# A change to a kernel

A Trainium2 kernel in raw Bass. Each change is traced through the code before it is run; then its result is given, and at the end why.

## The inputs

From the reference program:

~~~python
D_MODEL = 2048
BATCH = 1
SEQ = 256
DEPTH = 1
MIX_WIDTH = D_MODEL
POOL_WIDTH = MIX_WIDTH // 2
POOL_WINDOWS = (2, 4, 8, 16)
POOL_GROUP = POOL_WIDTH // len(POOL_WINDOWS)
ATTN_WIDTH = MIX_WIDTH - POOL_WIDTH
HEAD_DIM = 128
N_HEADS = ATTN_WIDTH // HEAD_DIM
DILATED_PATTERNS = ((128, 1), (512, 4), (2048, 16))
MAX_WINDOW = max(w for w, _ in DILATED_PATTERNS)
Q_BLOCK = 128
IN_WIDTH = POOL_WIDTH + 3 * ATTN_WIDTH
D_FF = 4 * D_MODEL
NORM_EPS = 1e-6
N_BRANCH = 4
BRANCH_WIDTH = 512
EPS = 1e-6
N_MOD = 6
DA_HEADS = 4
DA_QK_DIM = 64
DA_V_DIM = 128
N_BUCKETS = 32
MAX_DISTANCE = 128
ML_HEADS = 4
ML_DIM = 128
ML_CONV = 4
GLA_HEADS = 4
GLA_DK = 64
GLA_DV = 128
GLA_RANK = 16
GLA_TAU = 16.0
CHUNK = 64
S5_CH = 16
S5_GROUPS = BRANCH_WIDTH // S5_CH
S5_STATE = 64
FFN_HIDDEN = -(-(8 * D_MODEL) // (3 * 256)) * 256
DA_QK_W = DA_HEADS * 2 * DA_QK_DIM
DA_V_W = DA_HEADS * DA_V_DIM
ML_W = ML_HEADS * ML_DIM
GLA_K_W = GLA_HEADS * GLA_DK
GLA_V_W = GLA_HEADS * GLA_DV
def setup_inputs(seed=0):
    out = dict(first_inputs(seed))
    for name, value in second_inputs(seed + 1).items():
        if name != "x":
            out[name + "_2"] = value
    return out
def setup_inputs(seed=0):
    import zlib
    import numpy as np
    out = dict(_drawn_inputs(seed))
    spreads = {}
    factors = {'ada_b_2': 3.315,
     'norm_g_2': 7.569,
     'gla_ba_2': 6.012,
     's5_a_re_2': 64.0,
     's5_a_im_2': 64.0,
     's5_log_dt_2': 64.0,
     's5_b_re_2': 64.0,
     's5_b_im_2': 64.0,
     's5_c_re_2': 64.0,
     's5_c_im_2': 64.0,
     's5_glu_b_2': 64.0,
     'b_gate_2': 36.443,
     'rel_bias_2': 7.784}
    for name, (base, spread) in spreads.items():
        noise = np.random.default_rng([zlib.crc32(name.encode()), seed]).standard_normal(out[name].shape)
        drawn = base * np.exp(spread * noise) if base else spread * noise
        out[name] = __import__('jax').numpy.asarray(drawn.astype(out[name].dtype))
    for name, factor in factors.items():
        out[name] = (out[name] * factor).astype(out[name].dtype)
    return out
~~~

## The kernel

This version passes the check below. Parts that the changes do not touch are left out, as marked.

~~~python
from contextlib import ExitStack
import numpy as np
import concourse.bass as bass
from concourse import mybir
F32 = mybir.dt.float32
F32R = mybir.dt.float32r
ALU = mybir.AluOpType
ACT = mybir.ActivationFunctionType
AX_X = mybir.AxisListType.X
P = 128
S = 256
D = 2048
# ... lines 13 to 17 left out
COLS = 512
FT = COLS // P
# ... lines 20 to 22 left out
UB = FT // UK
D_FF = 4 * D
FFN = 5632
MLP_SUPER = D_FF // COLS
# ... lines 27 to 41 left out
IN_ORDER = (2, 4, 6, 3, 5, 1, 0, 7)
# ... lines 43 to 73 left out
QUAD = 32
# ... lines 75 to 197 left out
a_out_psum a_out hid_sq hid_turned hid_hi hid_ready ada_used mod_summed mod_ready gates_ready d_scores
# ... lines 199 to 204 left out
def two_blocks(nc, a, consts, columns, x_by_dim, s5_in, s5_blocks, small_in, wide_in2, out):
# ... lines 206 to 208 left out
    sem = {n: ctx.enter_context(nc.semaphore(n)) for n in SEMS}
# ... lines 210 to 218 left out
    hid_hi = sb("hid_hi_part", [P, 2, FT, S], F32R)
    hid_lo = sb("hid_lo_part", [P, 2, FT, S], F32R)
# ... lines 221 to 264 left out
    def T(t, n=None):
        return arena[:, t, :] if n is None else arena[:, t:t + n, :]
    def flat(ap):
        return ap.rearrange("p a b -> p (a b)")
    ident = C("ident")
    def held(buf, u):
        return flat(buf[:, u]).rearrange("p (k n) -> p k n", k=UK)
# ... lines 272 to 274 left out
    def merged(n):
        return x[:, FT * n:FT * n + FT]
    GATES = 4 * 4
    gate_raw = flat(row_store[:])
    def merged_tok(n):
        return flat(merged(n)).rearrange("p (t d) -> p t d", t=TT)
    def rotation(t):
        return T((58, 16)[t % 2], 4), T((62, 20)[t % 2], 4)
    S5_B, S5_C = (66, 52), (44, 48)
    s_in, s_c = ((sem[n + "0"], sem[n + "1"]) for n in ("s_in", "s_c"))
    BU, ROT = (T(24, 4), T(28, 4)), (T(32, 4), T(36, 4))
    def turned_level(n):
        return (GLA_LEVELS + (0, P))[n]
    GLA_STEPS = len(GLA_LEVELS) + 2
    def head_guess(n):
        return T((66, 48)[n], 4)
    def span(t, off, n):
        return arena[:, :, :].rearrange("p a b -> p (a b)")[:, t * S + off:t * S + off + n]
    pool_bufs = [span(40, 2 * (POOL_PAD + S) * i, 2 * (POOL_PAD + S)).rearrange("p (a b) -> p a b", a=2) for i in range(2)]
    x_tok = flat(x[:, :, :]).rearrange("p (t d) -> p t d", t=TT)
    def tok(t, n):
        return span(t, 0, TT * n).rearrange("p (t d) -> p t d", t=TT)
# ... lines 297 to 302 stand in the diff
    wide = span(48, 0, D)
    QUADS = P // QUAD
    def by_block(tiles):
        return flat(tiles).rearrange("p (t f g b) -> p t f g b", t=TT, f=FT, g=QUADS)
    def by_feature(tiles):
        return tiles.rearrange("p f (t g b) -> p t f g b", t=TT, g=QUADS)
    def quad(q):
        return slice(q * QUAD, (q + 1) * QUAD)
    XT = 16
    HALF_D = D // 2
    def half(h):
        return slice(h * HALF_D, (h + 1) * HALF_D)
    IN2_TILE = (8, 0, 4, None, 12, 16, 20, 24, 28, 32, 36, 40)
    STAGGER = LEAD
    MIX_COL, NEXT_COL = (8, 1), (0, 9)
    SUM_X, SUM_MLP, SUM_MID, SUM_Y, SUM_MIX, SUM_FFN, SUM_POOL, SUM_HEADS = range(8)
    SUM_BRANCH = {1: SUM_POOL, 2: SUM_HEADS}
    def inverse(i, t):
        return tok_inv[:, TT * i + t:TT * i + t + 1]
# ... lines 322 to 334 left out
    def _(sp):
# ... lines 336 to 341 left out
        def load(R, j, src, cond=True):
# ... lines 343 to 361 left out
        first = slice(IN_ORDER[0] * COLS, (IN_ORDER[0] + 1) * COLS)
        sp.dma_start(w_raw[:, 0, 0], w_in[0, :, 0, first]).then_inc(sem["first_in"], 16)
        sp.dma_start(w_raw[:, 0, 1], w_in[0, :, 1, first]).then_inc(raw_landed[0], 16)
        load_x(1)
        for q in range(1, RAW):
            load(0, q, w_in[q, :, :, first], cond=False)
# ... lines 368 to 387 left out
        with sp.Fori(0, MLP_SUPER // 2 - 1) as i:
            ada_col = sp.snap(i * ADA_COLS + G_MLP * ADA_COLS)
            cols = [sp.snap(i * (2 * COLS) + (1 + par) * COLS) for par in range(2)]
            rows = [sp.snap(i * (2 * UB) + k) for k in range(2 * UB)]
            for j in range(4 * UA):
                par, u = j // (2 * UA), j % (2 * UA)
                ada(ADA_ONE, j, i + G_MLP, lambda _: bass.ds(ada_col, ADA_COLS))
                if u < UA:
                    load(R_MLP + 1 + 4 * i, j, w_up[u, :, :, bass.ds(cols[par], COLS)])
                else:
                    n, k = (u - UA) // UB, (u - UA) % UB
                    load(R_MLP + 1 + 4 * i, j, w_down[bass.ds(rows[UB * par + k], 1), :, :, n * COLS:(n + 1) * COLS]
                         .rearrange("a p k n -> (a p) k n"))
        for j in range(3 * UA):
            g = G_MLP + MLP_SUPER // 2 - 1
            ada(ADA_TAIL, j, g, ada_cols(g))
            if j < UA:
                load(R_IN2 - 3, j, w_up[j, :, :, (MLP_SUPER - 1) * COLS:])
            else:
                c, n, k = MLP_SUPER - 3 + j // UA, j % UA // UB, j % UB
# ... lines 408 to 448 left out
        R = R_FFN + 2 + 3 * (FFN_SUPER - 3)
# ... lines 450 to 467 left out
    def _(pe):
        def mm(o, w, r, start=True, stop=True):
            return nc.tensor.matmul(o, w, r, start=start, stop=stop, skip_group_check=True)
        def unit(R, j, s, hi, lo, k0, first, last, ftiles=FT):
            pe.wait_ge(sem["lo_ready"], R * 8 + (j + 1))
            slot = j % LEAD
            for f in range(ftiles):
                o = SETS[s][f // 2][:, (f % 2) * S:(f % 2 + 1) * S]
                cols = slice(f * P, (f + 1) * P)
                for k in range(UK):
                    mm(o, w_hi[:, slot, k, cols], hi[:, k0 + k], start=first and k == 0 and f % 2 == 0, stop=False)
# ... lines 479 to 481 left out
        def early_unit(j, s, last):
# ... lines 483 to 485 left out
            def high(k):
                for f in range(FT):
# ... lines 488 to 497 left out
            for f in range(FT):
# ... lines 499 to 502 left out
        def token_unit(R, j, s, hi, lo, k0, first, last):
            pe.wait_ge(sem["lo_ready"], R * 8 + (j + 1))
            slot = j % LEAD
            for k in range(UK):
                for t in range(TT):
                    o, rows = SETS[s][t][:], slice(t * P, (t + 1) * P)
                    mm(o, hi[:, k0 + k, rows], w_hi[:, slot, k, :], start=first and k == 0, stop=False)
# ... lines 510 to 512 left out
        def token_half(j, s, t, hi, lo, k0, first, last, keep=0):
            o, rows = SETS[s][t][:], slice(t * P, (t + 1) * P)
            wh, wl = (held(b, j) for b in (hid_hi, hid_lo)) if j < keep else (b[:, j % LEAD] for b in (w_hi, w_lo))
            for k in range(UK):
                mm(o, hi[:, k0 + k, rows], wh[:, k, :], start=first and k == 0, stop=False)
# ... lines 518 to 520 left out
        def chunk(R, j0, H, s, hi=hop_hi, lo=hop_lo, nu=UA, ftiles=FT, ready=None, between=None):
            pe.wait_ge(drained[s], H + 1)
            for q in range(nu):
# ... lines 524 to 526 left out
                if between:
                    between(j0 + q)
        def token_chunk(R, j0, H, s, hi=hop_hi, lo=hop_lo, nu=UA, ready=None, between=None):
            pe.wait_ge(drained[s], H + 1)
            for q in range(nu):
                if ready:
                    ready(q)
                token_unit(R, j0 + q, s, hi, lo, UK * q, q == 0, q == nu - 1)
                if between:
                    between(j0 + q)
        def wide_chunk(c, between):
            for q in range(UA):
# ... lines 539 to 542 left out
                wh, wl = (flat(w[:, q % LEAD]).rearrange("p (k n) -> p k n", k=WIDE_K) for w in (w_hi, w_lo))
                tiles = [(SETS[i % 2][f], k, slice(f * P, (f + 1) * P)) for f in range(2) for k in range(WIDE_K)]
                for o, k, cols in tiles:
                    mm(o[:], wh[:, k, cols], flat(hop[:, k0 + k]), start=k0 + k == 0, stop=False)
# ... lines 547 to 549 left out
                between(UA * c + q)
# ... lines 551 to 559 left out
        def turn_chunk(n, c, src, banks):
            for f in range(FT):
# ... lines 562 to 565 left out
        def turn_hidden(src, m, sig, count):
            pe.wait_ge(sig, count)
            pe.wait_ge(sem["hid_ready"], m)
            for f in range(FT):
# ... lines 570 to 572 left out
            i.then_inc(sem["hid_turned"], 1)
# ... lines 574 to 640 left out
        for p in range(1, 8):
            (token_chunk if IN_ORDER[p] >= 6 else chunk)(R_IN, UA * p, H_IN + p // 2, p % 2, between=first_mixer)
# ... lines 643 to 667 left out
                normed(1 if i == 0 else 2)(at)
            token_unit(R_OUT, j, i % 2, hop_hi, hop_lo, UK * q, at == 0, at == UG - 1)
            last_heads(j)
        def down(R, j0, H, s0, par, ready, between=None):
            pe.wait_ge(sem["hid_ready"], ready)
            for n in range(4):
                s = (s0 + n) % 2
                token_chunk(R, j0 + UB * n, H + (s0 + n) // 2, s, hid_hi[:, par], hid_lo[:, par], UB, between=between)
        def last_rows(q):
            if q == 3:
                pe.wait_ge(drained[1], H_MLP + 1)
                pe.wait_ge(sem["xT_ready"], TURNED[3] + 3)
                turn_chunk(3, 3, x_tok, (5, 6))
            normed(3)(q)
        def turn_at(at, m):
            def steps(u):
                if u == at:
                    turn_hidden(HID_TOK, m, sem["hid_sq"], m + 1)
            return steps
# ... lines 687 to 698 stand in the diff
            for b in range(STAGGER):
                if t == 1:
                    pe.wait_ge(sem["xT_ready"], KEPT[n] + b + 1)
                for k in range(2 * b, 2 * b + 2):
                    m = nc.tensor.transpose(PS[4 + b][:, (k % 2) * P:(k % 2 + 1) * P],
                                            src[:, t, k * P:(k + 1) * P], ident)
                m.then_inc(sem["x_turned"], 1)
        def turn_rest(n, c, src):
            pe.wait_ge(sem["rows_ready"], ROW_SETS[n] + c + 1)
            pe.wait_ge(sem["xT_ready"], KEPT[n] + STAGGER + 2 * (c - 1))
            turn_chunk(n, c, src, ((4, 5), (6, 7))[c % 2])
        def staggered_chunk(n, R, H, src, between=None):
            pe.wait_ge(drained[0], H + 1)
            for t in range(TT):
                for q in range(STAGGER):
                    if t == 0:
                        if q == 3:
                            turn_half(n, 1, src)
# ... lines 717 to 726 left out
        pe.wait_ge(sem["hid_ready"], MLP_SUPER)
        for n in range(2):
            token_chunk(R, 16 + UB * n, H + 3, n, hid_hi[:, 1], hid_lo[:, 1], UB)
        def tiled_down(R, j0, H, hi, lo, before_last=None):
# ... lines 731 to 744 left out
        tiled_down(R, 20, H + 4, hid_hi[:, 1], hid_lo[:, 1], lambda: turn_half(5, 0, SCALED_TOK))
# ... lines 746 to 797 left out
        for h in range(BR_HEADS):
# ... lines 799 to 801 left out
            else:
                token_chunk(R_IN2, UA * c, H_IN2 + IN2_SLOT[c] // 2, IN2_SLOT[c] % 2, between=attention_steps(h))
        def head_norm(n):
            pe.wait_ge(sem["hn_sq"], n + 1)
            for b in range(2):
                m = mm(PS[6 + b][:, :], ones[:], flat(T((34, 44)[n] + 2 * b, 2)))
# ... lines 808 to 840 left out
        for h in range(BR_HEADS):
# ... lines 842 to 844 left out
            else:
                token_chunk(R_IN2, UA * c, H_IN2 + IN2_SLOT[c] // 2, IN2_SLOT[c] % 2, between=mlstm_steps(h))
# ... lines 847 to 919 left out
        def last_steps(u):
            if u == 2:
                pe.wait_ge(sem["s_z"], 1)
                pe.wait_ge(sem["glu_in"], 16)
                glu = flat(T(8, 8)).rearrange("p (k n) -> p k n", k=4)
# ... lines 925 to 935 left out
        def turn_merged(n):
# ... lines 937 to 940 left out
            for f in range(FT):
# ... lines 942 to 945 left out
        for i in range(4):
            R, H = R_GATE + 5 * i, H_GATE + 4 * i
            steps = (gla_steps, s5_steps, lambda u: s5_steps(40 + u), last_steps)[i]
            for n in range(4):
# ... lines 950 to 955 left out
                if n == 0:
                    pe.wait_ge(sem["hid_ready"], i + (MLP_SUPER + 1))
                token_chunk(R, 10 * n + UA, H + n, 1, hid_hi[:, 0], hid_lo[:, 0], UB, between=steps)
# ... lines 959 to 962 left out
        for c in range(3):
            token_chunk(R_OUT2, UA * c, H_OUT2 + c // 2, c % 2, ready=merged_split if c == 0 else None)
# ... lines 965 to 975 left out
        base = MLP_SUPER + 4
        staggered_chunk(7, R_FFN, H_FFN, Y_TOK)
        token_chunk(R_FFN, UA, H_FFN, 1)
        def ffn_step(R, H, at, par, m, between=None):
            token_chunk(R, at, H, 0)
            token_chunk(R, at + UA, H, 1)
            down(R, at + 16, H + 1, 0, par, m + (base + 1), between=between)
        PAIRS = FFN_SUPER // 2 - 1
        with pe.Fori(0, PAIRS) as i:
            for par in range(2):
                ffn_step(R_FFN + 2 + 6 * i, H_FFN + 1 + 6 * i + 3 * par, 24 * par, par, 2 * i + par)
        R, H = R_FFN + 2 + 6 * PAIRS, H_FFN + 1 + 6 * PAIRS
# ... lines 988 to 993 left out
        ffn_step(R, H, 0, 0, 2 * PAIRS, between=last_groups)
        token_chunk(R, 24, H + 3, 0)
        token_chunk(R, 24 + UA, H + 3, 1, between=last_groups)
        down(R, 40, H + 4, 0, 1, 2 * PAIRS + 1 + (base + 1), between=last_groups)
        pe.wait_ge(sem["hid_ready"], base + FFN_SUPER)
        for n in range(2):
            token_chunk(R, 48 + UB * n, H + 6, n, hid_hi[:, 0], hid_lo[:, 0], UB)
        tiled_down(R, 52, H + 7, hid_hi[:, 0], hid_lo[:, 0])
    @block.scalar
    def _(act):
        def copy(o, i, scale=1.0):
            return nc.scalar.activation(o, i, ACT.Copy, scale=scale)
        def split(R, j, first=False, cols=COLS):
            act.wait_ge(raw_landed[j % RAW], (R * (8 // RAW) + j // RAW) * 16 + 16)
            if not first:
                act.wait_ge(sem["unit_done"], R * 8 + (j - LEAD + 1))
            copy(w_hi[:, j % LEAD, :, 0:cols], w_raw[:, j % RAW, :, 0:cols]).then_inc(sem["hi_ready"], 1)
        def held_split(R, j):
            act.wait_ge(raw_landed[j % RAW], (R * (8 // RAW) + j // RAW) * 16 + 16)
            copy(held(hid_hi, j), w_raw[:, j % RAW]).then_inc(sem["hi_ready"], 1)
        def halves(ap):
            return ap.rearrange("p (a b) -> p a b", a=2)
        def store_values(s, tile):
            for t in range(TT):
                m = copy(T(tile, 4)[:, :, t * P:(t + 1) * P], SETS[s][t][:].rearrange("p (h d) -> p h d", h=4))
# ... lines 1019 to 1021 left out
        def branch_hi(first, n, name):
            for k in range(first, first + n):
                copy(hop_hi[:, k], T(k), scale=vec(name, k % BRANCH_TILES)).then_inc(sem["hop_hi"], 1)
# ... lines 1025 to 1036 left out
        def evict_turned(n, c, banks, scale, bias=None):
            act.wait_ge(sem["x_turned"], TURNED[n] + c + 1)
            for f in range(FT):
                k = FT * c + f
                o, i = T(XT + k), PS[banks[f // 2]][:, (f % 2) * S:(f % 2 + 1) * S]
                if bias is None:
                    m = copy(o, i, scale=scale(k))
# ... lines 1044 to 1053 left out
        def hi_pair(n, b):
            act.wait_ge(sem["xT_ready"], TURNED[n] + b // 2 + 1)
            copy(hop_hi[:, 2 * b:2 * b + 2], T(XT + 2 * b, 2)).then_inc(sem["hop_hi"], 2)
        DT, MAG, THR, SIN, HALF = 0, 1, 2, 3, 4
        act.wait_ge(sem["cleared"], 1)
        copy(tok_guess[:, 0:1], ones[:, 0:1])
        act.wait_ge(sem["vec_in"], 16)
        for b in range(KT // 2):
# ... lines 1062 to 1064 left out
            for k in range(2 * b, 2 * b + 2):
                m = copy(hop_hi[:, k], T(XT + k), scale=vec("norm_mix_g", k))
            m.then_inc(sem["hop_hi"], 2)
            if b == 0:
                act.wait_ge(sem["first_in"], 16)
                copy(w_hi[:, 0, 0], w_raw[:, 0, 0]).then_inc(sem["first_hi"], 1)
                act.wait_ge(raw_landed[0], 16)
                act.wait_ge(sem["first_hi"], 1)
                copy(w_hi[:, 0, 1], w_raw[:, 0, 1]).then_inc(sem["hi_ready"], 1)
            else:
                split(R_IN, b, first=b < LEAD)
        def first_mixer(u):
# ... lines 1077 to 1085 left out
            if u == 17:
                act.wait_ge(sem["bias_psum"], 1)
                copy(span(32, 0, 384)[0:BR_HEADS, :], PS[4][0:BR_HEADS, 0:384]).then_inc(sem["bias_copied"], 1)
# ... lines 1089 to 1097 left out
            for h in range(HEADS):
# ... lines 1099 to 1105 left out
                if u == SCORES_AT[h] + TURN_LATER:
# ... lines 1107 to 1109 left out
                    copy(span(49, CW * (h % 4), CW), PS[6][:, 0:CW]).then_inc(sem["a_probsT"], 1)
                if h < HEADS // 2 and u == SCORES_AT[h] + TURN_LATER + 1:
                    act.wait_ge(sem["a_out_psum"], h + 1)
                    copy(T(8 + h), PS[7][:, 0:S]).then_inc(sem["a_out"], 1)
            for i, first in enumerate((0, 2)):
                if u == (57, 59)[i]:
                    for g, bank in zip(POOL_ORDER[first:first + 2], ((4, 5), (6, 7))[i]):
# ... lines 1117 to 1132 left out
        for j in range(4 * UA):
# ... lines 1134 to 1138 left out
            if j in (2, 3):
                act.wait_ge(sem["a_out_psum"], HEADS // 2 + j - 1)
                copy(T(8 + 2 * j, 2), halves(PS[(7, 5)[j - 2]][:])).then_inc(sem["a_out"], 1)
            if j == 2:
                branch_guess(1)
            if j == 3:
                act.wait_ge(sem["a_out"], HEADS // 2 + 2)
                branch_hi(12, 4, "attn_out_norm_g")
                squares(2, 1, 8)
            if j == 9:
                branch_guess(2)
            for c in range(3):
                if j == OUT_LAST[c] + 1:
                    i = OUT_GROUPS.index((c, 1))
                    act.wait_ge(drained[i % 2], out_evicted(i))
                    token_square(SUM_MLP, c, x_tok, 40)
                if j == OUT_LAST[c] + 3:
                    evict_turned(3, c, (5, 6), lambda k: vec("norm_mlp_g", k))
            b = j - 3 * UA
            if 0 <= b < 6:
                act.wait_ge(sem["unit_done"], R_OUT * 8 + 3 * UA + b + 1)
# ... lines 1160 to 1173 stand in the diff
        for j in range(UA):
            split(R_MLP, j + LEAD)
            if j == 0:
                act.wait_ge(drained[1], H_MLP + 1)
                token_square(SUM_MLP, 3, x_tok, 40).then_inc(sem["tok_sums"], 1)
            if j == 2:
                evict_turned(3, 3, (5, 6), lambda k: vec("norm_mlp_g", k))
                hi_pair(3, 6)
                hi_pair(3, 7)
            if j == 5:
# ... lines 1184 to 1194 stand in the diff
                    hidden_relu(0, H_MLP + 5 * i + 3, 2 * i + 2)
        def both_squares():
            act.wait_ge(drained[0], H_IN2)
            act.wait_ge(sem["s_spilled"], 16 * S5_TILES)
            token_square(SUM_MID, 0, x_tok, 16)
            act.wait_ge(sem["half_gained"], 1)
            return token_square(SUM_Y, 0, Y_TOK, 20)
        def half_square(n, t, spare):
            k = 2 * t + n - 2
            cols = part(n)
            act.wait_ge(sem["half_added"], k + 1)
            nc.scalar.activation(span(spare, 0, COLS), x_tok[:, t, cols], ACT.Square, accum_out=sums[:, SUM_MID, t, n:n + 1])
            act.wait_ge(sem["half_gained"], 2 + k + 1)
            return nc.scalar.activation(span(spare + 2, 0, COLS), Y_TOK[:, t, cols], ACT.Square,
                                        accum_out=sums[:, SUM_Y, t, n:n + 1])
        def pair_guess(k, t):
            act.wait_ge(sem["tok_var"], k)
            cols = slice(TT * SUM_MID + t, TT * SUM_Y + t + 1, TT)
            inverse_root(tok_guess[:, cols], tok_var[:, cols]).then_inc(sem["tok_guess"], 1)
        def hi_half(n, t, b):
            cols = slice(t * P, (t + 1) * P)
            act.wait_ge(sem["xT_ready"], KEPT[n] + STAGGER * t + b + 1)
            copy(hop_hi[:, 2 * b:2 * b + 2, cols], T(XT + 2 * b, 2)[:, :, cols]).then_inc(sem["hop_hi"], 1)
        def act_rest_pair(n, c, gain, shift):
            act.wait_ge(sem["x_turned"], TURNED[n] + 2 * STAGGER + c - 1)
            act.wait_ge(sem["xT_ready"], KEPT[n] + 2 * STAGGER + 2 * (c - 2))
            for f in range(2):
                k = FT * c + f
                m = nc.scalar.activation(T(XT + k), PS[(4, 6)[c % 2]][:, f * S:(f + 1) * S],
                                         ACT.Identity, scale=gain[:, k:k + 1], bias=mod[:, shift * KT + k:shift * KT + k + 1])
            m.then_inc(sem["xT_ready"], 1)
        def hi_rest(n, b):
            act.wait_ge(sem["xT_ready"], KEPT[n] + 2 * STAGGER + b - 4 + 1)
# ... lines 1228 to 1235 stand in the diff
                both_squares()
        def act_turned_half(n, t, b, gain, shift):
            act.wait_ge(sem["x_turned"], TURNED[n] + STAGGER * t + b + 1)
            act.wait_ge(sem["xT_ready"], KEPT[n] + STAGGER * t + b)
            for k in range(2 * b, 2 * b + 2):
                m = nc.scalar.activation(T(XT + k)[:, t * P:(t + 1) * P], PS[4 + b][:, (k % 2) * P:(k % 2 + 1) * P], ACT.Identity,
                                         scale=gain[:, k:k + 1], bias=mod[:, shift * KT + k:shift * KT + k + 1])
            m.then_inc(sem["xT_ready"], 1)
        act.wait_ge(drained[1], H_IN2)
        token_square(SUM_MID, 1, x_tok, 24)
        held_split(R_IN2, 0)
        act.wait_ge(sem["half_gained"], 2)
        token_square(SUM_Y, 1, Y_TOK, 28)
        half_square(2, 0, 4)
        half_square(3, 0, 8).then_inc(sem["tok_sums"], 1)
        pair_guess(3, 0)
        split(R_IN2, 1)
        act_turned_half(5, 0, 0, gain5, 0)
# ... lines 1254 to 1267 left out
        def projection_unit(c, q):
# ... lines 1269 to 1273 left out
            if ahead[0] == 3:
                copy(small(w_hi, slot), small(w_raw, slot)).then_inc(sem["hi_ready"], 2)
            else:
                copy(w_hi[:, slot], w_raw[:, slot]).then_inc(sem["hi_ready"], 1)
        def wide_lo(c, q):
# ... lines 1279 to 1282 left out
            for f in range(2):
                m = copy(T(IN2_TILE[c] + 2 * half_chunk + f), SETS[(IN2_SLOT[c] + half_chunk) % 2][f][:, S:2 * S])
            m.then_inc(sem["wide_lo"], 1)
        for c in range(4):
            for q in range(SMALL_UNITS if c == 3 else UA):
# ... lines 1288 to 1294 left out
                if (c, q) == (1, 6):
                    act.wait_ge(sem["gain_turned"], 1)
                    copy(gain_rows[32:32 + KT, :], PS[4][32:32 + KT, 0:P]).then_inc(sem["gain_rows"], 1)
# ... lines 1298 to 1300 left out
        copy(gate_rows[:, 0, :], narrow[0:BR_HEADS, 0:S])
        copy(gate_rows[:, 1, :], narrow[32:32 + BR_HEADS, 0:S])
        copy(gla_a, narrow[64:64 + GLA_RANK, 0:S]).then_inc(drained[1], 1)
# ... lines 1304 to 1306 left out
        for h in range(BR_HEADS):
            c = 4 + h
            for q in range(UA):
# ... lines 1310 to 1319 left out
                if q == 4 and h == 3:
                    act.wait_ge(sem["m_BT"], 1)
                    copy(BT[:].rearrange("p a b -> p (a b)"), PS[7][:, CW:CW + TT * BR_HEADS]).then_inc(sem["m_rows"], 1)
                if q == 5:
                    act.wait_ge(sem["d_probsT_psum"], h + 1)
                    copy(span(37, CW, CW), PS[7][:, 0:CW]).then_inc(sem["d_probsT"], 1)
                if q == 6:
                    act.wait_ge(sem["d_out_psum"], h + 1)
                    copy(T(h), PS[6][:, S:2 * S]).then_inc(sem["d_out"], 1)
# ... lines 1329 to 1335 left out
        def seed_bias(g):
            act.wait_ge(drained[0], H_GATE + g + 1)
            act.wait_ge(sem["gate_rows_in"], 16 * (g + 1))
            for t in range(TT):
                m = copy(SETS[0][t][:], gate_raw)
# ... lines 1341 to 1347 left out
        for h in range(BR_HEADS):
            c = 8 + h
            for q in range(UA):
# ... lines 1351 to 1373 left out
                if q == 6:
                    act.wait_ge(sem["m_ST_psum"], h + 1)
                    copy(span(52, CW, CW), PS[7][:, 0:CW]).then_inc(sem["m_ST"], 1)
# ... lines 1377 to 1382 left out
        def gla_steps(u):
# ... lines 1384 to 1387 left out
            if u == 34:
# ... lines 1389 to 1393 left out
                for par in range(2):
                    m = copy(x_att[:, par], halves(PS[4 + par][:, 0:2 * P]))
                m.then_inc(sem["g_x_copied"], 1)
            if u == 36:
                act.wait_ge(sem["hid_ready"], MLP_SUPER + 1)
                act.wait_ge(sem["g_out_psum"], 1)
                for b in range(2):
                    m = copy(T(2 * b, 2), halves(PS[6 + b][:]), scale=GLA_SCALE)
# ... lines 1402 to 1408 left out
        def s5_evict(t, part):
# ... lines 1410 to 1415 left out
            for b in range(2):
                m = copy(BU[part][:, 2 * b:2 * b + 2], halves(PS[4 + b][:]))
# ... lines 1418 to 1436 left out
        for i in range(4):
            source = (0, 4, 0, 24)[i]
            for j in range(40):
                split(R_GATE + 5 * i, j + LEAD)
                if j == (4 if i == 3 else 0):
# ... lines 1442 to 1444 left out
                    copy(hid_hi[:, 0], T(source, FT)).then_inc(sem["op_hi"], 1)
                if (i, j) == (0, 37):
                    s5_evict(0, 0)
                if j % 10 == 7:
# ... lines 1449 to 1452 left out
                    else:
                        if (i, n) == (1, 0):
                            act.wait_ge(sem["hid_ready"], MLP_SUPER + 2)
                        else:
                            act.wait_ge(sem["sig_free"], 4 * (i - 1) + n)
                        o = T(4, FT)
                    for t in range(TT):
                        m = nc.scalar.activation(flat(o)[:, t * COLS:(t + 1) * COLS], SETS[0][t][:], ACT.Sigmoid)
# ... lines 1461 to 1464 left out
                if i == 3 and j in (13, 23, 33):
                    n = j // 10 - 1
                    act.wait_ge(sem["merged_turned"], n + 1)
                    act.wait_ge(sem["hid_ready"], MLP_SUPER + 4)
                    for b in range(2):
                        m = copy(T(16 + FT * n + 2 * b, 2), halves(PS[5 + b][:]))
                    m.then_inc(sem["merged_kept"], 1)
                b = j - 31
                if i == 3 and 0 <= b < 6:
                    act.wait_ge(sem["unit_done"], (R_GATE + 15) * 8 + 30 + b + 1)
                    act.wait_ge(sem["merged_kept"], b // 2 + 1)
                    copy(hop_hi[:, UK * b:UK * b + UK], T(16 + UK * b, UK)).then_inc(sem["merged_hi"], 1)
# ... lines 1477 to 1483 left out
        for j in range(4 * UA - LEAD):
            split(R_OUT2, j + LEAD)
            if j == 2:
                act.wait_ge(sem["merged_turned"], 4)
                for b in range(2):
                    copy(hop_hi[:, 12 + 2 * b:14 + 2 * b], halves(PS[5 + b][:])).then_inc(sem["merged_hi"], 1)
# ... lines 1490 to 1507 left out
        mix_square(3, 1, span(69, 0, COLS)).then_inc(sem["mix_read"], 1)
        row_guess(7, MIX_COL[1])
        act_turned_half(7, 0, 0, gain7, 3)
        hi_half(7, 0, 0)
        act_turned_half(7, 0, 1, gain7, 3)
        hi_half(7, 0, 1)
        act_turned_half(7, 0, 2, gain7, 3)
        hi_half(7, 0, 2)
        split(R_FFN, 2)
        act.wait_ge(sem["res_ready"], 3)
        row_square(1, 0, 24)
        hi_half(7, 0, 3)
        act.wait_ge(sem["res_ready"], 4)
        row_square(1, 1, 28).then_inc(sem["tok_sums"], 1)
        split(R_FFN, 3)
        row_guess(8, NEXT_COL[1])
        for b in (0, 2):
            act_turned_half(7, 1, b, gain7, 3)
# ... lines 1526 to 1532 stand in the diff
                m = nc.scalar.activation(SILU_TOK[:, t], SETS[0][t][:], ACT.Silu)
            m.then_inc(drained[0], 1)
        for j in range(2 * UA):
            split(R_FFN, j + LEAD)
            if 1 <= j <= 2:
                hi_rest(7, 2 * j + 3)
            if j < 2:
                act_rest_pair(7, j + 2, gain7, 3)
                hi_rest(7, 2 * j + 4)
            if j == 7:
                silu()
        PAIRS = FFN_SUPER // 2 - 1
        with act.Fori(0, PAIRS) as i:
            for j in range(48):
                split(R_FFN + 2 + 6 * i, j + LEAD)
                if j % 24 == 9:
                    product_hi(j // 24, 2 * i + (MLP_SUPER + j // 24))
                if j % 24 == 7:
                    silu()
        R, m = R_FFN + 2 + 6 * PAIRS, 2 * PAIRS + MLP_SUPER
        for j in range(48):
# ... lines 1554 to 1558 left out
            if j == 44:
                hidden_hi(0, m + 2)
            if j == 42:
                act.wait_ge(sem["gain_turned"], 2)
                copy(gain_rows[64:64 + KT, :], PS[4][64:64 + KT, 0:P]).then_inc(sem["gain_rows"], 1)
# ... lines 1564 to 1578 left out
    def _(dve):
        V = nc.vector
# ... lines 1581 to 1587 left out
        def split(R, j, cols=COLS):
            dve.wait_ge(sem["hi_ready"], R * 8 + (j + 1))
            V.tensor_tensor(w_lo[:, j % LEAD, :, 0:cols], w_raw[:, j % RAW, :, 0:cols],
                            w_hi[:, j % LEAD, :, 0:cols].bitcast(F32), ALU.subtract).then_inc(sem["lo_ready"], 1)
        def held_split(R, j):
            dve.wait_ge(sem["hi_ready"], R * 8 + (j + 1))
            V.tensor_tensor(held(hid_lo, j), w_raw[:, j % RAW], held(hid_hi, j).bitcast(F32), ALU.subtract).then_inc(sem["lo_ready"], 1)
# ... lines 1595 to 1614 left out
        def branch_lo(first, n, name):
            for k in range(first, first + n):
                i = HOP[1] + (k + BRANCH_TILES // 2) % BRANCH_TILES if k < BRANCH_TILES else HOP[2] + k - BRANCH_TILES
                dve.wait_ge(sem["hop_hi"], i + 1)
                stt(hop_lo[:, k], T(k), vec(name, k % BRANCH_TILES), hop_hi[:, k].bitcast(F32),
                    ALU.mult, ALU.subtract).then_inc(sem["hop_ready"], 1)
# ... lines 1621 to 1634 left out
        def lo_pair(n, b):
            dve.wait_ge(sem["hop_hi"], HOP[n] + 2 * (b + 1))
            V.tensor_tensor(hop_lo[:, 2 * b:2 * b + 2], T(XT + 2 * b, 2), hop_hi[:, 2 * b:2 * b + 2].bitcast(F32),
                            ALU.subtract).then_inc(sem["hop_ready"], 2)
# ... lines 1639 to 1649 left out
        for b in range(KT // 2):
            dve.wait_ge(sem["hop_hi"], 2 * (b + 1))
            for k in range(2 * b, 2 * b + 2):
                m = stt(hop_lo[:, k], T(XT + k), vec("norm_mix_g", k), hop_hi[:, k].bitcast(F32), ALU.mult, ALU.subtract)
# ... lines 1654 to 1659 left out
        def negative_lambda():
            dve.wait_ge(sem["exps_ready"], 1)
            then(V.tensor_tensor(lam_s[:, 4:5], lam_s[:, 3:4], lam_s[:, 2:3], ALU.subtract))
# ... lines 1663 to 1725 left out
        def pool_end(g):
# ... lines 1727 to 1730 left out
            stt(u, total[:, :, POOL_PAD:], 1.0 / POOL_WINDOWS[g], u, ALU.mult, ALU.subtract).then_inc(sem["pooled"], 1)
# ... lines 1732 to 1766 left out
        def s5_factor():
            for o, p0, p1, op in ((FRE, (RE, are), (IM, aim), ALU.add), (FIM, (IM, are), (RE, aim), ALU.subtract)):
# ... lines 1769 to 1772 left out
        def s5_outputs():
# ... lines 1774 to 1780 left out
            then(V.tensor_tensor(s5c[0][:], s5c[0][:], by_im[0], ALU.subtract))
            then(stt(s5c[1][:], s5c[1][:], -1.0, by_im[1], ALU.mult, ALU.subtract))
        def s5_powers(levels):
            for l in levels:
# ... lines 1785 to 1792 left out
                then(V.tensor_tensor(c1, c1, v(T0), ALU.subtract))
# ... lines 1794 to 1852 left out
                lo_pair(3, j - 3 * UA)
        def hidden_lo(par, m):
            dve.wait_ge(sem["hid_hi"], m + 1)
            for b in range(2):
                i = V.tensor_tensor(hid_lo[:, par, 2 * b:2 * b + 2], halves(PS[5 + b][:]),
                                    hid_hi[:, par, 2 * b:2 * b + 2].bitcast(F32), ALU.subtract)
            i.then_inc(sem["hid_ready"], 1)
        def down_ends(R, j, j0, s0, at):
            q = j - j0
            if 0 <= q < 4 * UB and q % UB == UB - 1:
                n = q // UB
                add_tokens(R, j, (s0 + n) % 2, at, n)
        for j in range(UA):
            split(R_MLP, j + LEAD)
            if j == 3:
                lo_pair(3, 6)
                lo_pair(3, 7)
            if j == 4:
                token_variance(2, SUM_MLP, sem["tok_sums"], 2)
# ... lines 1872 to 1886 stand in the diff
        dve.wait_ge(sem["mod_ready"], G_MLP + MLP_SUPER // 2 - 1)
        then(stt(gain5, mod[:, KT:2 * KT], 1.0, vec("norm_g_2", 0, KT), ALU.add, ALU.mult))
        V.tensor_tensor(gain6, mod[:, 2 * KT:3 * KT], vec("norm_g_2", KT, KT), ALU.mult).then_inc(sem["gain_ready"], 1)
        dve.wait_ge(sem["gain_ready"], 1)
        dve.wait_ge(sem["wide_in"], 16)
        def turned_half(n, t, b, gain, shift):
            dve.wait_ge(sem["x_turned"], TURNED[n] + STAGGER * t + b + 1)
            dve.wait_ge(sem["xT_ready"], KEPT[n] + STAGGER * t + b)
            for k in range(2 * b, 2 * b + 2):
                m = V.tensor_scalar(T(XT + k)[:, t * P:(t + 1) * P], PS[4 + b][:, (k % 2) * P:(k % 2 + 1) * P],
                                    gain[:, k:k + 1], mod[:, shift * KT + k:shift * KT + k + 1], ALU.mult, ALU.add)
            m.then_inc(sem["xT_ready"], 1)
        def rest_pair(n, c, gain, shift):
            dve.wait_ge(sem["xT_ready"], KEPT[n] + 2 * STAGGER + 2 * (c - 2) + 1)
            for f in range(2):
                k = FT * c + 2 + f
                m = V.tensor_scalar(T(XT + k), PS[(5, 7)[c % 2]][:, f * S:(f + 1) * S],
                                    gain[:, k:k + 1], mod[:, shift * KT + k:shift * KT + k + 1], ALU.mult, ALU.add)
            m.then_inc(sem["xT_ready"], 1)
        def lo_half(n, t, b):
            cols = slice(t * P, (t + 1) * P)
            dve.wait_ge(sem["hop_hi"], HOP[n] + STAGGER * t + b + 1)
            V.tensor_tensor(hop_lo[:, 2 * b:2 * b + 2, cols], T(XT + 2 * b, 2)[:, :, cols],
                            hop_hi[:, 2 * b:2 * b + 2, cols].bitcast(F32), ALU.subtract).then_inc(sem["hop_ready"], 1)
        def gained(t, n):
            return V.tensor_tensor(Y_TOK[:, t, part(n)], x_tok[:, t, part(n)], wide[:, part(n)], ALU.mult)
        for j in range(3 * UA - LEAD):
# ... lines 1914 to 1920 stand in the diff
                partial_sums(G_MLP + MLP_SUPER // 2 - 1)
            if j in (17, 19):
                n = j // 19
                dve.wait_ge(drained[n], H_IN2)
                for t in range(TT):
                    m = gained(t, n)
                m.then_inc(sem["half_gained"], 1)
        def last_part(n, t):
            k = 2 * t + n - 2
            if t == 0:
                dve.wait_ge(sem["half_done"], n - 1)
            else:
                dve.wait_ge(sem["unit_done"], (R_MLP + 29) * 8 + 20 + UB * (n - 1))
            V.tensor_tensor(x_tok[:, t, part(n)], SETS[n % 2][t][:], x_tok[:, t, part(n)], ALU.add).then_inc(sem["half_added"], 1)
            dve.wait_ge(sem["half_added"], k + 1)
            gained(t, n).then_inc(sem["half_gained"], 1)
            if t == 1:
                dve.sem_inc(drained[n % 2], 1)
        def pair_variance(k, t):
# ... lines 1940 to 1982 left out
        def projection_unit(c, q):
# ... lines 1984 to 1986 left out
            if ahead[0] == 3:
                V.tensor_tensor(small(w_lo, slot), small(w_raw, slot), small(w_hi, slot).bitcast(F32),
                                ALU.subtract).then_inc(sem["lo_ready"], 2)
            else:
                V.tensor_tensor(w_lo[:, slot], w_raw[:, slot], w_hi[:, slot].bitcast(F32), ALU.subtract).then_inc(sem["lo_ready"], 1)
# ... lines 1992 to 2055 left out
        for h in range(BR_HEADS):
            for q in range(UA):
# ... lines 2058 to 2067 left out
                if h == 1 and q == 4:
                    dve.wait_ge(sem["m_log"], 1)
                    then(stt(soft, z, 0.0, soft, ALU.min, ALU.subtract))
                    then(V.tensor_tensor_scan(b, ones[0:rows, 0:1].to_broadcast([rows, S]), soft, 0.0, ALU.mult, ALU.add))
                    stt(a_row, ig, gate_b[:, 0:1], b, ALU.add, ALU.subtract).then_inc(sem["m_rows"], 1)
        def mlstm_weights(h):
# ... lines 2074 to 2087 left out
            stt(st[:, 0, 4:6], st[:, 0, 0:2], -1.0, BT[:, :, h], ALU.mult, ALU.subtract).then_inc(sem["m_A"], 1)
# ... lines 2089 to 2105 left out
        def level_args(level):
# ... lines 2107 to 2111 left out
            for t in range(2):
                V.tensor_tensor(to[:, 0, t], now[:, t], start[:, t].to_broadcast([P, nb, level]), ALU.subtract)
                m = V.tensor_tensor(to[:, 1, t], end[:, t].to_broadcast([P, nb, level]), now[:, t], ALU.subtract)
            m.then_inc(sem["g_arg"], 1)
        for h in range(BR_HEADS):
            for q in range(UA):
# ... lines 2118 to 2133 left out
                if h == 2 and q == 5:
                    dve.wait_ge(sem["g_log"], 1)
                    dve.wait_ge(sem["m_conv"], 1)
                    then(stt(la, la, 0.0, T(10, 2), ALU.min, ALU.subtract))
# ... lines 2138 to 2159 left out
        def gla_steps(u):
# ... lines 2161 to 2163 left out
            if u % 4 == 3 and n < GLA_STEPS - 1:
# ... lines 2165 to 2167 left out
                accs = [span(48 + 2 * par, 0, 512).rearrange("p (a b) -> p a b", a=4) for par in range(2)]
                tmps = [span((52, 56)[par], 0, 512).rearrange("p (a b) -> p a b", a=4) for par in range(2)]
                if n == 0:
                    dve.wait_ge(sem["m_ST_psum"], BR_HEADS)
                for par in range(2):
                    m = V.tensor_tensor(tmps[par] if n else accs[par], PS[4 + par][:].rearrange("p (a b) -> p a b", a=4),
# ... lines 2174 to 2176 left out
                if n:
                    for par in range(2):
                        m = V.tensor_tensor(accs[par], accs[par], tmps[par], ALU.add)
# ... lines 2180 to 2203 left out
        def s5_task(t, k):
# ... lines 2205 to 2227 left out
            elif k == 5:
                then(V.tensor_tensor(rot[1], bu[0], rot[1], ALU.subtract))
# ... lines 2230 to 2235 left out
            elif k == 12:
                V.tensor_tensor(rot[0], rot[0], rot[1], ALU.subtract).then_inc(sem["s_x"], 1)
# ... lines 2238 to 2267 left out
        for i in range(4):
            R, H = R_GATE + 5 * i, H_GATE + 4 * i
            source = (0, 4, 0, 24)[i]
            for j in range(40):
# ... lines 2272 to 2274 left out
                if j == (5 if i == 3 else 1):
                    dve.wait_ge(sem["op_hi"], i + 1)
                    V.tensor_tensor(hid_lo[:, 0], T(source, FT), hid_hi[:, 0].bitcast(F32),
                                    ALU.subtract).then_inc(sem["hid_ready"], 1)
                if j % 10 == 9:
                    n = j // 10
                    sig = T(4, FT) if i else merged(n)
# ... lines 2282 to 2293 left out
                if i == 3 and 0 <= b < 6:
                    dve.wait_ge(sem["merged_hi"], b + 1)
                    V.tensor_tensor(hop_lo[:, UK * b:UK * b + UK], T(16 + UK * b, UK), hop_hi[:, UK * b:UK * b + UK].bitcast(F32),
                                    ALU.subtract).then_inc(sem["merged_ready"], 1)
# ... lines 2298 to 2314 left out
        for j in range(4 * UA - LEAD):
            split(R_OUT2, j + LEAD)
            if j == 3:
                dve.wait_ge(sem["merged_hi"], UA)
                for b in range(2):
                    V.tensor_tensor(hop_lo[:, 12 + 2 * b:14 + 2 * b], halves(PS[5 + b][:]),
                                    hop_hi[:, 12 + 2 * b:14 + 2 * b].bitcast(F32), ALU.subtract).then_inc(sem["merged_ready"], 1)
# ... lines 2322 to 2385 left out
        def turn_product(n):
            q = n // 2
            for g in range(2 * (n % 2), 2 * (n % 2) + 2):
                m = V.transpose(by_feature(T(PROD_T, FT))[quad(g), :, :, q], by_block(T(20, FT))[quad(q), :, :, g])
            if n == 7:
                m.then_inc(sem["hid_turned"], 1)
        def product_lo(par, m):
            dve.wait_ge(sem["hid_hi"], m + 1)
            V.tensor_tensor(hid_lo[:, par], T(PROD_T, FT), hid_hi[:, par].bitcast(F32), ALU.subtract).then_inc(sem["hid_ready"], 1)
# ... lines 2395 to 2405 left out
        with dve.Fori(0, PAIRS) as i:
            R, H = R_FFN + 2 + 6 * i, H_FFN + 1 + 6 * i
            for j in range(48):
                split(R, j + LEAD)
                par = j // 24
                if j % 24 < 8:
                    dve.wait_ge(drained[1], H + (3 * par + 1))
                    turn_product(j % 24)
                if j % 24 == 11:
                    product_lo(par, 2 * i + (MLP_SUPER + par))
                if j % 24 == 15:
                    dve.wait_ge(sem["unit_done"], R * 8 + (j + 1))
                    product(H + 3 * par)
                down_ends(R, j, 24 * par + 16, 0, ACC_TOK)
        R, H, m0 = R_FFN + 2 + 6 * PAIRS, H_FFN + 1 + 6 * PAIRS, MLP_SUPER + 2 * PAIRS
        for j in range(48):
            split(R, j + LEAD)
            par = j // 24
            if j % 24 < 8:
                dve.wait_ge(drained[1], H + (3 * par + 1))
                turn_product(j % 24)
            if j % 24 == 11:
                product_lo(par, m0 + par)
            if j % 24 == 15:
                dve.wait_ge(sem["unit_done"], R * 8 + (j + 1))
                product(H + 3 * par)
            if j == 45:
                hidden_lo(0, m0 + 2)
            down_ends(R, j, 24 * par + 16, 0, ACC_TOK)
# ... lines 2435 to 2443 left out
        R = R + 6
# ... lines 2445 to 2488 left out
    def _(pool):
# ... lines 2490 to 2505 left out
        for o in s5c:
            small(flat(o[:]), s5_in[:, at:at + 256])
# ... lines 2508 to 2546 left out
        def table_level(t, l):
# ... lines 2548 to 2554 left out
            then(G.tensor_tensor(cn, cn, tmp, ALU.subtract))
# ... lines 2556 to 2560 left out
        for t in range(S5_TILES):
            pool.wait_ge(sem["hid_ready"], 3 * t + 1)
# ... lines 2563 to 2571 left out
            pool.wait_ge(sem["hid_ready"], 3 * t + 2)
            table_level(t, 6)
            pool.wait_ge(sem["hid_ready"], 3 * t + 3)
            table_level(t, 7)
            pool.dma_start(s5_scratch[t], flat(T(16, 12))).then_inc(sem["s_spilled"], 16)
# ... lines 2577 to 2619 left out
        pool.dma_start(flat(T(8, 8)).rearrange("p (k n) -> p k n", k=4),
# ... lines 2621 to 2662 left out
~~~

## The check

Each version is built for the chip and then run in the instruction-level simulator with its race detector on. The run must end, and the outputs must be finite and agree with the reference within bounds. A version can fail by a data race, a semaphore race, a deadlock, NaN or inf, wrong values, a read of memory that it has not written, or a refusal by the build. The simulator fills memory that was never written with NaN and refuses most reads of bytes that still belong to an earlier tile.

## Change 1, to the kernel above

~~~diff
--- before.py
+++ after.py
@@ -297,6 +297,7 @@
     def part(c):
         return slice(c * COLS, (c + 1) * COLS)
     HID_TOK, SILU_TOK, PROD_TOK = tok(0, COLS), tok(16, COLS), tok(20, COLS)
+    HID_B, HID_T = 4, 8
     PROD_T = 24
     Y_TOK, SCALED_TOK = tok(32, D), tok(0, D)
     MIX_TOK, ACC_TOK, LAST_TOK = tok(0, D), tok(0, D), tok(32, D)
@@ -687,12 +688,12 @@
         token_chunk(R_MLP, 0, H_MLP, 0, ready=last_rows)
         with pe.Fori(0, MLP_SUPER // 2 - 1) as i:
             R, H = R_MLP + 1 + 4 * i, H_MLP + 5 * i
-            token_chunk(R, 0, H, 1, between=turn_at(3, 2 * i))
-            down(R, 8, H + 1, 0, 0, 2 * i + 1, between=turn_at(11, 2 * i + 1))
+            token_chunk(R, 0, H, 1)
+            down(R, 8, H + 1, 0, 0, 2 * i + 1)
             token_chunk(R, 16, H + 3, 0)
             down(R, 24, H + 3, 1, 1, 2 * i + 2)
         R, H = R_MLP + 29, H_MLP + 35
-        token_chunk(R, 0, H, 1, between=turn_at(3, MLP_SUPER - 2))
+        token_chunk(R, 0, H, 1)
         down(R, 8, H + 1, 0, 0, MLP_SUPER - 1, between=turn_at(11, MLP_SUPER - 1))
         def turn_half(n, t, src):
             pe.wait_ge(sem["rows_ready"], ROW_SETS[n] + t + 1)
@@ -1160,14 +1161,24 @@
                 hi_pair(3, b)
         def hidden_relu(s, H, m):
             if not isinstance(m, int) or m > 0:
-                act.wait_ge(sem["hid_turned"], m)
+                act.wait_ge(sem["hid_turned"], m + m - 1)
             for t in range(TT):
                 i = nc.scalar.activation(HID_TOK[:, t], SETS[s][t][:], ACT.Relu, scale=inverse(SUM_MLP, t))
             i.then_inc(drained[s], 1)
             act.wait_ge(drained[s], H + 2)
             nc.scalar.activation(T(0, FT), T(0, FT), ACT.Square).then_inc(sem["hid_sq"], 1)
+        def move_blocks(m, first, n):
+            act.wait_ge(sem["hid_turned"], m + m + 1)
+            for k in range(first, first + n):
+                q, g = k // QUADS, k % QUADS
+                i = copy(by_feature(T(HID_T, FT))[quad(g), :, :, q], by_block(T(HID_B, FT))[quad(q), :, :, g])
+            if first + n == QUADS * QUADS:
+                i.then_inc(sem["hid_turned"], 1)
+        def moved_hi(par, m):
+            act.wait_ge(sem["hid_turned"], m + m + 2)
+            copy(hid_hi[:, par], T(HID_T, FT)).then_inc(sem["hid_hi"], 1)
         def hidden_hi(par, m):
-            act.wait_ge(sem["hid_turned"], m + 1)
+            act.wait_ge(sem["hid_turned"], m + MLP_SUPER)
             for b in range(2):
                 i = copy(hid_hi[:, par, 2 * b:2 * b + 2], halves(PS[5 + b][:]))
             i.then_inc(sem["hid_hi"], 1)
@@ -1184,11 +1195,18 @@
                 token_guess(2, SUM_MLP)
         act.wait_ge(sem["inverse_ready"], 2)
         hidden_relu(0, H_MLP, 0)
+        move_blocks(0, 0, 10)
         with act.Fori(0, MLP_SUPER // 2 - 1) as i:
             for j in range(4 * UA):
                 split(R_MLP + 1 + 4 * i, j + LEAD)
-                if j in (4, 12):
-                    hidden_hi(0 if j == 4 else 1, 2 * i + (0 if j == 4 else 1))
+                if j in (4, 20):
+                    moved_hi(j // 20, 2 * i + j // 20)
+                if j < 3:
+                    move_blocks(2 * i, 10 + 2 * j, 2)
+                if 11 <= j < 19:
+                    move_blocks(2 * i + 1, 2 * (j - 11), 2)
+                if 27 <= j < 32:
+                    move_blocks(2 * i + 2, 2 * (j - 27), 2)
                 if j == 7:
                     hidden_relu(1, H_MLP + 5 * i, 2 * i + 1)
                 if j == 23:
@@ -1228,8 +1246,13 @@
             copy(hop_hi[:, 2 * b:2 * b + 2], T(XT + 2 * b, 2)).then_inc(sem["hop_hi"], 2)
         for j in range(3 * UA - LEAD):
             split(R_MLP + 29, j + LEAD)
+            if j < 3:
+                move_blocks(MLP_SUPER - 2, 10 + 2 * j, 2)
             if j in (4, 12):
-                hidden_hi(0 if j == 4 else 1, MLP_SUPER - (2 if j == 4 else 1))
+                if j == 4:
+                    moved_hi(0, MLP_SUPER - 2)
+                else:
+                    hidden_hi(1, MLP_SUPER - 1)
             if j == 7:
                 hidden_relu(1, H_MLP + 35, MLP_SUPER - 1)
             if j == 18:
@@ -1526,7 +1549,7 @@
             hi_half(7, 1, b)
             hi_half(7, 1, b + 1)
         def product_hi(par, m):
-            act.wait_ge(sem["hid_turned"], m + 1)
+            act.wait_ge(sem["hid_turned"], m + MLP_SUPER)
             copy(hid_hi[:, par], T(PROD_T, FT)).then_inc(sem["hid_hi"], 1)
         def silu():
             for t in range(TT):
@@ -1872,15 +1895,24 @@
             if j == 5:
                 token_inverse(2, SUM_MLP)
                 dve.sem_inc(sem["inverse_ready"], 1)
+        def turn_blocks(m):
+            dve.wait_ge(sem["hid_sq"], m + 1)
+            V.transpose(flat(T(HID_B, FT)), flat(T(0, FT))).then_inc(sem["hid_turned"], 1)
+        def moved_lo(par, m):
+            dve.wait_ge(sem["hid_hi"], m + 1)
+            V.tensor_tensor(hid_lo[:, par], T(HID_T, FT), hid_hi[:, par].bitcast(F32), ALU.subtract).then_inc(sem["hid_ready"], 1)
+        turn_blocks(0)
         with dve.Fori(0, MLP_SUPER // 2 - 1) as i:
             R, H = R_MLP + 1 + 4 * i, H_MLP + 5 * i
             for j in range(4 * UA):
                 split(R, j + LEAD)
-                if j in (5, 13):
-                    hidden_lo(0 if j == 5 else 1, 2 * i + (0 if j == 5 else 1))
+                if j in (5, 21):
+                    moved_lo(j // 21, 2 * i + j // 21)
                 down_ends(R, j, 8, 0, x_tok)
                 down_ends(R, j, 24, 1, x_tok)
                 ada(ADA_ONE, j, i + G_MLP)
+                if j in (10, 26):
+                    turn_blocks(2 * i + (1 if j == 10 else 2))
                 if j == 28:
                     partial_sums(i + G_MLP)
                     modulation(i + G_MLP)
@@ -1914,7 +1946,10 @@
             down_ends(R_MLP + 29, j, 16, 0, x_tok)
             split(R_MLP + 29, j + LEAD)
             if j in (5, 13):
-                hidden_lo(0 if j == 5 else 1, MLP_SUPER - (2 if j == 5 else 1))
+                if j == 5:
+                    moved_lo(0, MLP_SUPER - 2)
+                else:
+                    hidden_lo(1, MLP_SUPER - 1)
             down_ends(R_MLP + 29, j, 8, 0, x_tok)
             ada(ADA_TAIL, j, G_MLP + MLP_SUPER // 2 - 1)
             if j == 18:
~~~

### Trace

1. The hunks in the diff's order.
- Names: `HID_B, HID_T = 4, 8`, arena tiles 4..7 and 8..11.
- PE: `turn_at` goes for hidden chunks m = 0..14; only m = 15 is still transposed by PE (banks 5, 6).
- ACT helpers: `hidden_relu` waits `hid_turned >= 2m-1`; new `move_blocks` and `moved_hi`; `hidden_hi` waits `m + MLP_SUPER`.
- ACT loop: copies of blocks at j<3, 11..18, 27..31; `moved_hi` at 4 and 20; ten blocks before the loop.
- ACT tail: the last six blocks of m = 14, `moved_hi(0,14)`, `hidden_hi(1,15)`.
- ACT FFN: `product_hi` waits `m + MLP_SUPER`.
- DVE: `turn_blocks` (T(0,4) to T(4,4)) before the loop and at j = 10, 26; `moved_lo` at 5, 21.
- DVE tail: `moved_lo(0,14)`, `hidden_lo(1,15)`.

2. Constants. D_FF = 8192 and COLS = 512, so MLP_SUPER = 16 and FT = 4. The pass has PE units 0..7 (up), 8..15 (down), 16..23 (up), 24..31 (down); `down` has four parts of UB = 2 units. The Fori loops run i = 0..6. The tail handles m = 14 and 15.

3. Does the split transpose give the right layout? `V.transpose(flat(T(4,4)), flat(T(0,4)))` on [128,1024] transposes each 32x32 block where it lies: the Trainium skill's VectorE page says that DVE transposes 32x32 blocks independently. HID_TOK is (t, 512 features), so column t*512 + f*128 + g*32 + b in partition quad q holds token t*128+32q+p. After the transpose, partition 32q+p of that block holds feature g*32+p and column b holds token 32q+b. `move_blocks` copies `by_block(...)[quad(q), :, :, g]` to `by_feature(...)[quad(g), :, :, q]`: both views are [32, t, f, b]. The destination is partition 32g+p, tile f, column t*128+32q+b. That is feature by token, the same mapping as `turn_product`. Values are right.

4. Is every block copied once? k = 0..15 with q = k//4, g = k%4. m = 0: 0..9, then j = 0,1,2 give 10..15. Odd m: j = 11..18 give 0,2,..,14, two each. Even m of a next trip: j = 27..31 give 0..9, then 10..15. For i = 6, `2*i+2` = 14, and the tail's j<3 finishes m = 14. `first + n == 16` occurs once per m, so one ACT increment per m.

5. Operand legality. ACT copies between different partition quadrants, SBUF to SBUF, 32 partitions, starts at multiples of 32, fp32, dims [32,2,4,32]. Dim 0 steps one row and later dims stay inside it. The kept `copy(gate_rows[:, 1, :], narrow[32:32 + BR_HEADS, 0:S])` is also an ACT copy whose input partitions start at 32 and output elsewhere. The DVE transpose has both dims multiples of 32 and one input, so no two-input quadrant hazard arises. Nothing here is refused by a rule in view.

6. Semaphore `hid_turned`. DVE adds 1 per m in 0..14 and ACT adds 1 per m in 0..14: after m it is 2m+2, so 30 after m = 14. PE's `turn_hidden` for m = 15 makes 31. `hidden_hi(1, 15)` waits 15+16 = 31. First product: `product_hi` with m = 16 waits 32 = 31+1. Last FFN chunk: FFN_SUPER = 11, PAIRS = 4, m+2 = 26, wait 42 = 31+11. The counts match. Another wait on `hid_turned` in left-out lines cannot be checked.

7. Can different increments meet one wait? DVE's increment for m+1 follows `hid_sq >= m+2`. ACT issues that square after `moved_hi` of m, which waited for 2m+2. For m = 0: `moved_hi` at j = 4, square of chunk 1 at j = 7. For m = 1: `moved_hi` at j = 20, square of chunk 2 at j = 23. For m = 14: j = 4 and j = 7 of the tail, and PE's increment waits `hid_sq` 16. So the order is strictly DVE, ACT, DVE, ACT, and finally PE. No wait can be met by a wrong increment.

8. Buffer T(0,4). `hidden_relu(m)` overwrites it after 2m-1, which is DVE's increment for m-1: m = 1 waits 1, m = 2 waits 3, m = 15 waits 29. DVE reads it only after `hid_sq >= m+1`, posted by the Square. In the tail PE reads chunk 15 after `hid_sq` 16. Closed.

9. Buffer T(4,4). DVE rewrites it for m+1 after `hid_sq >= m+2`; ACT's sixteen reads for m precede that. The non-last copies carry no increment, but ACT is strict FIFO by the Trainium skill's TensorE page, the final copy's increment was waited for by ACT, and the Square comes behind. ACT reads after `hid_turned >= 2m+1`. Closed.

10. Buffer T(8,4). Readers of chunk m are ACT's `moved_hi` and DVE's `moved_lo`. The next writer is `move_blocks(m+1)`, gated by DVE's transpose increment 2m+3. On DVE `moved_lo` is at j = 5 and 21, the transpose at 10 and 26, so the read precedes in DVE's queue, which is FIFO. For m = 14, `moved_lo` is at j = 5 of the tail and nothing moves afterwards. The later `half_square(2,0,4)` and `half_square(3,0,8)` write tiles 4..11 as scratch; they wait `half_added`, which DVE posts later than `moved_lo`. Closed.

11. Buffers hid_hi and hid_lo. Half 0 is rewritten at j = 4; its last PE reader was units 8..15 of the previous trip. Half 1 is rewritten at j = 20 (before: 12); its reader was units 24..31 of the trip before. `split` at those steps waits for unit j of this trip, so PE is past them. PE's `down` waits `hid_ready` 2i+1 at unit 8 and 2i+2 at unit 24, fed by DVE at j = 5 and 21. Values flow in time.

12. Deadlock? ACT at j = 11 waits for DVE's j = 10 transpose, which needs `hi_ready` from ACT's j = 10 and `hid_sq` from ACT's j = 7. ACT at j = 27 needs DVE's j = 26, which needs ACT's j = 23 and 26. DVE at j = 21 needs ACT's j = 20 `moved_hi`, whose blocks ended at j = 18. On PE `hid_ready` 2i+2 is needed only at unit 24, after step 21. Before the loop, ACT's `move_blocks(0,0,10)` needs `turn_blocks(0)`, which needs only the Square just issued and DVE's R_MLP splits, all fed by earlier ACT steps. No cycle.

13. Banks 5 and 6 for m = 15: `turn_hidden` waits `hid_ready >= 15`, given by `moved_lo(14)`. Their previous printed contents came from `turn_chunk(3, 3, ...)`, evicted by ACT at j = 2 of R_MLP, ahead of every hidden chunk in ACT's queue; the Square behind `hid_sq` 16 is far later. Closed.

14. Are tiles 4..11 free throughout the MLP? The printed earlier users are the branches T(k), k<16, read by `branch_hi` on ACT and `branch_lo` on DVE, before this stage in both queues. The first DVE write follows `hid_sq`; the first ACT write follows DVE's increment. So both sides are ordered. SCALED_TOK (tiles 0..15) is written for the next norm, after the tail sums. Pool's S5 tables spill T(16,12), outside 4..11; Pool's temporaries are in left-out lines. Pool waits on `hid_ready` 3t+1..3t+3, still one increment per chunk, only later for odd m, and `both_squares` waits for the spills after that.

15. Weighing. No printed line yields a fault: layout, counts, reuse and progress all close. The riskiest new access is `move_blocks` writing T(8,4) while `moved_lo` may read it, closed by `act.wait_ge(sem["hid_turned"], m + m + 1)` behind DVE's queue order. What remains is an unseen user of tiles 4..11 or an unseen wait on `hid_turned`. The forecast is a pass.

Verdict before the run: it passes the check (chance of passing: 80 in 100).

### Result

The version passed the check. It also gave the right result on a Trainium2 chip.

## Why change 1 passed

A near version deadlocked:

~~~text
DeadlockException: Deadlock detected!
simulate(): machine quiescent with 19 timeline(s) still parked — deadlock:
  core 0 I-11845: parked on SemWait { wait: SyncWait { sync_type: semaphore, id: 151, ant_name: Some("hid_turned"), wait_mode: sem_ge_reg, wait_value: None, wait_reg: Some("Activation_tmp_11842") }, receive_overhead_ns: 8 }
  core 0 I-15008: parked on SemWait { wait: SyncWait { sync_type: semaphore, id: 115, ant_name: Some("hi_ready"), wait_mode: sem_ge_reg, wait_value: None, wait_reg: Some("DVE_tmp_15005") }, receive_overhead_ns: 7 }
[cut]
~~~

From that version to this one:

~~~diff
--- before.py
+++ after.py
@@ -1202,8 +1202,10 @@
                 if j in (4, 20):
                     moved_hi(j // 20, 2 * i + j // 20)
-                if 10 <= j < 18:
-                    move_blocks(2 * i + 1, 2 * (j - 10), 2)
-                if 26 <= j < 32:
-                    move_blocks(2 * i + 2, (0, 3, 6, 9, 12, 14)[j - 26], (3, 3, 3, 3, 2, 2)[j - 26])
+                if j < 3:
+                    move_blocks(2 * i, 10 + 2 * j, 2)
+                if 11 <= j < 19:
+                    move_blocks(2 * i + 1, 2 * (j - 11), 2)
+                if 27 <= j < 32:
+                    move_blocks(2 * i + 2, 2 * (j - 27), 2)
                 if j == 7:
                     hidden_relu(1, H_MLP + 5 * i, 2 * i + 1)
~~~

The easiest place to break is chunk 0's handoff. `move_blocks(0, 0, 10)` before the loop copies only blocks 0 to 9 and posts nothing, because the increment stands under `if first + n == QUADS * QUADS:`. `moved_hi` at j = 4 of the first trip waits for `m + m + 2` = 2, and `turn_blocks(0)` has supplied only 1. The line that closes it is `if j < 3: move_blocks(2 * i, 10 + 2 * j, 2)`: blocks 10 to 15, the last call reaching 14 + 2 = 16.

The near version lacks that line. Its `26 <= j < 32` calls copy all sixteen blocks, but of chunk `2 * i + 2`, so chunk 0 is never finished. ACT then waits at j = 4 for a second `hid_turned` that nobody posts. DVE's `split` at j = 5 needs the `hi_ready` of ACT's j = 5, which stands behind that wait. The message shows this pair: an Activation wait on `hid_turned` and a DVE wait on `hi_ready`. It prints no values, so the trip and j are likely, derived from the code. The shift from 10 to 11 and 26 to 27 does not explain the hang: ACT issues its own `split` before `move_blocks`, so DVE's printed `split` at that j is already fed.

The rule, every awaited count needs a reachable increment, comes from the code.

The trace in hindsight. The forecast was right. Step 4 decided it by counting blocks per chunk, including 10 to 15 of m = 0, and "one ACT increment per m"; steps 6, 7 and 12 carried that into counts and progress. Recounted: 2m + 2 gives 30 after m = 14, 31 after PE's turn, 32 for the first product, and 31 + 11 = 42 at the end.

Step 12 did not name the j = 4 wait where the near version likely stopped; step 4 covers it. Step 14 left Pool's temporaries open, and steps 6 and 15 other `hid_turned` waits, all in left-out lines. The pass settles these for the simulator. The correct chip result supports the cross-quadrant ACT copies of step 5 for that run.

To carry over. When a copy is cut into pieces spread over loop steps and only the last piece signals, list the pieces for the chunk started before the loop, one in the loop and the last in the tail, and check that each reaches the signalling piece before its wait.
